# A change to a kernel

A Trainium2 kernel in Tile. Each change is traced through the code before it is run; then its result is given, and at the end why.

## The inputs

From the reference program:

~~~python
D_MODEL = 1024
BATCH = 1
SEQ = 256
DEPTH = 2
N_EVEN = (DEPTH + 1) // 2
N_ODD = DEPTH // 2
RMS_EPS = 1e-6
A_HEADS = 8
A_KV_HEADS = 2
A_HEAD_DIM = 64
A_WINDOW = 128
B_HEADS = 4
B_KEY_DIM = 64
B_VAL_DIM = 128
B_GATE_RANK = 16
B_GATE_TAU = 16.0
B_CHUNK = 64
C_HEADS = 8
C_HEAD_DIM = 128
C_BLOCK = 256
C_TOPK = 3
C_ROW_BLOCK = 128
REL_BUCKETS = 32
REL_MAX_DIST = 128
REL_HEADS = 8
MOE_GROUPS = 4
MOE_EXPERTS_PER_GROUP = 8
MOE_EXPERTS = MOE_GROUPS * MOE_EXPERTS_PER_GROUP
MOE_TOPK = 2
MOE_HIDDEN = 512
MOE_ROW_BLOCK = 128
EVEN_SPLITS = (A_HEADS * A_HEAD_DIM, A_KV_HEADS * A_HEAD_DIM, A_KV_HEADS * A_HEAD_DIM,
               B_HEADS * B_KEY_DIM, B_HEADS * B_KEY_DIM, B_HEADS * B_VAL_DIM,
               B_HEADS * B_VAL_DIM, B_GATE_RANK)
EVEN_IN = sum(EVEN_SPLITS)
EVEN_MIX = A_HEADS * A_HEAD_DIM + B_HEADS * B_VAL_DIM
ODD_MIX = C_HEADS * C_HEAD_DIM
DEPTH_2 = 1
NSA_HEADS = 8
NSA_KV_GROUPS = 2
NSA_HEAD_DIM = 64
CMP_LEN = 32
CMP_STRIDE = 16
def setup_inputs(seed=0):
    out = dict(first_inputs(seed))
    for name, value in second_inputs(seed + 1).items():
        if name != "x":
            out[name + "_2"] = value
    return out
def setup_inputs(seed=0):
    import zlib
    import numpy as np
    out = dict(_drawn_inputs(seed))
    spreads = {}
    factors = {'a_q_norm': 3.801,
     'a_k_norm': 2.677,
     'a_sinks': 3.364,
     'c_q_norm': 8.0,
     'c_k_norm': 5.949,
     'moe_b_group': 4.232,
     'moe_b_expert': 3.59,
     'attn_norm_2': 5.194,
     'cmp_pos_2': 28.352,
     'hg_norm_2': 32.728,
     'ffn_norm_2': 11.629,
     'b_grp_2': 9.439,
     'b_rtr_2': 35.191,
     'final_norm_2': 26.838}
    for name, (base, spread) in spreads.items():
        noise = np.random.default_rng([zlib.crc32(name.encode()), seed]).standard_normal(out[name].shape)
        drawn = base * np.exp(spread * noise) if base else spread * noise
        out[name] = jnp.asarray(drawn.astype(out[name].dtype))
    for name, factor in factors.items():
        out[name] = (out[name] * factor).astype(out[name].dtype)
    return out
~~~

## The kernel

This version passes the check below. Parts that the changes do not touch are left out, as marked.

~~~python
import math
from contextlib import ExitStack
import numpy as np
import concourse.bass as bass
import concourse.tile as tile
from concourse import mybir
FT = mybir.dt.float32
FR = mybir.dt.float32r
I32 = mybir.dt.int32
U32 = mybir.dt.uint32
AF = mybir.ActivationFunctionType
OP = mybir.AluOpType
# ... lines 13 to 16 left out
D = 1024
KC = D // P
# ... lines 19 to 21 left out
NEG = -1e30
E = 32
CAP = 64
RING = 9
def host_constants():
# ... lines 27 to 58 left out
    same = (i[:, None] // 64) == (i[None, :] // 64)
    c["k_gla"] = (same & (i[:, None] <= i[None, :])).astype(np.uint32)
    lv = []
    for b in (64, 32, 16, 8, 4, 2):
        blk = (i[:, None] // b) == (i[None, :] // b)
        lv.append(blk & (i[:, None] % b < b // 2) & (i[None, :] % b >= b // 2))
    lv.append(np.eye(P, dtype=bool))
# ... lines 66 to 94 left out
    add = np.where(cm, 0, NEG).astype(f)
    add[:, :, 15] = 2 * NEG
    c["k_cmp"] = np.concatenate([add.reshape(P, -1), cm.astype(f).reshape(P, -1)], 1)
# ... lines 98 to 107 left out
class Net:
    def __init__(self, tc, ctx, A, out):
# ... lines 110 to 114 left out
        self.ps = pool("ps", 8, space=PSUM)
        self.dp = pool("scratch", space=DRAM)
        self.flip = 0
        self.queue, self.live = [], {}
        self.free, self.reserve, self.wanted = RING, 0, []
# ... lines 120 to 131 left out
        self.fp = self.fb.enter_context(tc.tile_pool(name="first", bufs=1, side="right"))
        self.rb = ExitStack()
        self.rp = self.rb.enter_context(tc.tile_pool(name="rows", bufs=1, side="right"))
# ... lines 135 to 138 left out
    def slot(self, dtype=FT):
# ... lines 140 to 142 left out
        return self.ring.tile([P, 4096], dtype, name="slot", tag="slot")
    def outputs(self, c):
# ... lines 145 to 148 left out
        self.wanted.append(use)
# ... lines 150 to 156 left out
    def plan(self, key, parts, shape):
        self.queue.append((key, parts, shape))
# ... lines 159 to 162 left out
            t = self.ring.tile([P, 4096], FT, name="slot", tag="slot")
# ... lines 164 to 167 left out
    def get(self, key):
        if key not in self.live:
            self.pump()
        return self.live[key]
    def done(self, *keys, reserve=0):
        for key in keys:
            del self.live[key]
        self.release(len(keys), reserve)
    def flag(self, key, lat=0.0):
        self.flags[key] = self.now + lat
    def weave(self, *gens):
        th = [[g, self.now, ()] for g in gens]
        while th:
            best = None
            for x in th:
# ... lines 183 to 188 left out
                if best is None or r < best[0]:
# ... lines 190 to 205 left out
        return self.ps.tile(list(shape), FT, name="ps", tag="ps")
    def copy(self, out, in_, eng=None):
        if eng is None:
# ... lines 209 to 217 left out
    def mm(self, out, lhsT, rhs, start, stop):
        self.nc.tensor.matmul(out, lhsT=lhsT, rhs=rhs, start=start, stop=stop)
# ... lines 220 to 227 left out
    def setup(self):
        nc, A, c = self.nc, self.A, self.cp
        cc = c.tile([P, KC], FT, name="cc")
        nc.scalar.dma_start(cc, A["c"][0].rearrange("(p k) -> p k", k=KC))
        nc.scalar.dma_start(self.km, A["k_main"])
        self.load_x()
        self.pump()
        self.condz = self.fp.tile([P, KC, 63], FT, name="condz")
        nc.gpsimd.memset(self.condz, 0.0)
        self.rows = []
        for l in range(2):
            r = (c if l else self.rp).tile([P, D], FT, name=f"rows{l}")
            nc.gpsimd.memset(r, 0.0)
            self.rows.append(r)
            self.load_rows(l)
            if l == 0:
                nc.scalar.activation(self.condz[:, :, 31], cc, AF.Silu)
                for t in range(NT):
                    for n in range(2):
                        self.square(t, n)
        nc.scalar.dma_start(r[8:9], A["attn_norm_2"])
        nc.scalar.dma_start(r[9:10], A["ffn_norm_2"])
        self.fl = self.fp.tile([P, P], FT, name="fl")
        nc.scalar.dma_start(self.fl, A["k_flip"])
    def load_rows(self, l):
        A, r = self.A, self.rows[l]
        self.nc.scalar.dma_start(r[0:6], A["ada_b"][l].rearrange("(v n) -> v n", n=D))
        self.nc.scalar.dma_start(r[6:7], A["norm1_w"][l:l + 1])
        self.nc.scalar.dma_start(r[7:8], A["norm2_w"][l:l + 1])
# ... lines 257 to 263 stand in the diff
            for g in range(4):
# ... lines 265 to 273 stand in the diff
        mods = list(mods)
        i = 0
        for y in gen:
            yield y
            i += 1
            while at and i >= at[0]:
                at.pop(0)
                yield self.mod(*mods.pop(0))
        for m in mods:
            yield self.mod(*m)
    def bcast(self, l, v):
        sel = self.cp.tile([P, P], FT, name="sel", bufs=2)
        self.nc.vector.tensor_copy(sel, self.selc[:, v:v + 1].to_broadcast([P, P]))
        p = [self.psum(), self.psum()]
        for n in range(2):
            self.mm(p[n], sel, self.rows[l][:, 512 * n:512 * n + 512], True, True)
        return p
    def norm_coeffs(self, l, w, shift=None, scale=None):
        nc = self.nc
        p = self.psum((P, KC, 16))
        rows = self.rows[l].rearrange("v (p k) -> v k p", k=KC)
        for k in range(KC):
            self.mm(p[:, k], rows[:, k], self.selc, True, True)
        cf = self.cp.tile([P, 2, KC], FT, name="cf", bufs=2)
        nc.vector.tensor_copy(cf[:, 0], p[:, :, w])
        if scale is not None:
            nc.vector.scalar_tensor_tensor(cf[:, 0], p[:, :, scale], 1.0, cf[:, 0], op0=OP.add, op1=OP.mult)
        if shift is not None:
            nc.vector.tensor_copy(cf[:, 1], p[:, :, shift])
        self.coef = (cf[:, 0], None if shift is None else cf[:, 1])
# ... lines 304 to 307 left out
    def rstd(self, out, ssq, n):
        cols = out.shape[-1]
        self.nc.vector.tensor_scalar(out, ssq, 1.0 / n, EPS, op0=OP.mult, op1=OP.add)
# ... lines 311 to 319 left out
    def affine(self, out, p, k, eng):
        na, nb = self.coef
        a = na[:, k:k + 1]
        if eng == "a":
            if nb is None:
# ... lines 325 to 327 left out
        elif nb is None:
            self.nc.vector.tensor_scalar(out, p, a, None, op0=OP.mult)
        else:
            self.nc.vector.tensor_scalar(out, p, a, nb[:, k:k + 1], op0=OP.mult, op1=OP.add)
    def transpose_x(self, r, sink, mid=None):
# ... lines 333 to 335 left out
        if mid is not None:
            mid()
        self.warm(3)
# ... lines 339 to 364 left out
    def prep(self):
        nc = self.nc
        while self.cq and len(self.ready) < len(self.wbufs) - 1:
# ... lines 368 to 382 left out
            self.ready.append((wh, wl))
            if (c, k) == self.last[key]:
                self.done(key)
    def slab(self, act, nk, groups):
        for half in groups:
            out = None
            for k2 in range(0, nk, 2):
# ... lines 390 to 392 left out
                if out is None:
                    out = [self.psum((P, T if t is None else n)) for t, c0, n, sink in half]
                for p, (t, c0, n, sink) in zip(out, half):
                    c = slice(c0, c0 + n)
                    q = slice(0, T) if t is None else slice(P * t, P * t + P)
                    for k in range(2):
                        kk = k2 + k
                        a, b = (wh[:, k, c], wl[:, k, c]), tuple(x[:, q] for x in act[kk])
                        if t is None:
# ... lines 402 to 406 left out
                    yield ((0.65 if t is None else 1.3 * n / 512), 0.0)
# ... lines 408 to 416 left out
            def f(p):
                sl = slice(512 * n, 512 * n + 512)
                xs = self.x[:, t, sl]
                if gate:
                    tmp = self.cp.tile([P, 512], FT, name="junk", bufs=2)
                    nc.vector.tensor_mul(tmp, p, self.ga[:, sl])
                    nc.vector.tensor_add(xs, xs, tmp)
                else:
                    nc.vector.tensor_add(xs, xs, p)
                if last:
                    self.square(t, n)
# ... lines 428 to 432 left out
    def plan_rows(self, key, w, nk, grouped=False):
        n = w.shape[1]
        if grouped:
            src = w.rearrange("(g r d) n -> g d r n", g=2, d=64)
            self.plan(key, lambda t: [(t[64 * g:64 * g + 64], src[g]) for g in range(2)], [nk, n])
        else:
            src = w.rearrange("(k p) n -> p k n", p=P)
            self.plan(key, lambda t: [(t, src)], [nk, n])
# ... lines 441 to 456 left out
    def bias_tile(self, i, out, raw, after=None):
# ... lines 458 to 462 left out
        if after is not None:
# ... lines 464 to 471 left out
    def head_norm(self, pool, qk, heads, hd, tag):
        nc = self.nc
        n = heads * hd
        sq = pool.tile([P, n], FT, name="sq", tag=tag + "sq")
        ssq = pool.tile([P, heads], FT, name="hssq", tag=tag + "ssq", bufs=2)
        r = pool.tile([P, heads], FT, name="hr", tag=tag + "r", bufs=2)
        flat = qk.rearrange("p h d -> p (h d)")
        nc.vector.tensor_mul(sq, flat, flat)
        nc.vector.tensor_reduce(ssq, sq.rearrange("p (h d) -> p h d", h=heads), axis=AX.X, op=OP.add)
        self.rstd(r, ssq, hd)
        nc.vector.tensor_mul(qk, qk, r[:, :, None].to_broadcast([P, heads, hd]))
    def plan_even(self):
        A = self.A
        w = A["even_w_in"][0]
        wo = A["even_w_out"][0]
        cols = lambda key, c0, n: self.plan_cols(key, w, c0, n)
        ada = lambda *m: [self.plan_mod(*x) for x in m]
        ada((0, 0, 0), (0, 0, 1), (0, 1, 0), (0, 1, 1))
        cols("e_qa", 0, 512)
        cols("e_ka", 512, 256)
        self.ev = [[(0, 2, 0)], [(0, 2, 1)], [(0, 3, 0), (0, 3, 1)], [(0, 4, 0), (0, 4, 1)],
                   [(0, 5, 0), (0, 5, 1)], [(1, 0, 0), (1, 0, 1)], [(1, 1, 0), (1, 1, 1)]]
        ada(*self.ev[0])
        cols("e_qb", 768, 512)
        ada(*self.ev[1])
        cols("e_vb", 1280, 512)
        ada(*self.ev[2])
        cols("e_rb", 1792, 512)
        ada(*self.ev[3])
# ... lines 501 to 508 stand in the diff
        nc.scalar.dma_start(wab, A["even_w_in"][0].rearrange("(p k) n -> p k n", k=KC)[:, :, 2304:2320])
        gup = g.tile([16, 256], FT, name="gup")
        nc.scalar.dma_start(gup, A["b_gate_up"][0])
        gb = g.tile([P, 2], FT, name="gb")
        nc.scalar.dma_start(gb, A["b_gate_bias"][0].rearrange("(h p) -> p h", p=P), allow_slow_non_contiguous=True)
        self.onw = g.tile([P, P], FT, name="onw")
        nc.scalar.dma_start(self.onw, A["b_out_norm"].to_broadcast([P, P]))
        scan = g.tile([P, T], FT, name="scan")
        nc.scalar.dma_start(scan, A["k_scan"])
        mk = g.tile([P, P], U32, name="mk")
        nc.scalar.dma_start(mk, A["k_gla"])
        nw = g.tile([P, 2], FT, name="nw")
        for s in range(2):
            nc.scalar.dma_start(nw[64 * s:64 * s + 64, 0:1], A["a_q_norm"][0].rearrange("(d o) -> d o", o=1))
            nc.scalar.dma_start(nw[64 * s:64 * s + 64, 1:2], A["a_k_norm"][0].rearrange("(d o) -> d o", o=1))
        sk = g.tile([P, 8], FT, name="sk")
        nc.scalar.dma_start(sk, A["a_sinks"].to_broadcast([P, 8]))
        self.gc, self.sc_ = (wab, gup, gb, scan, mk), (nw, sk)
    def gate_split(self, g):
        wab = self.gc[0]
        wh = g.tile([P, KC, 16], FR, name="wabh")
        wl = g.tile([P, KC, 16], FR, name="wabl")
        self.nc.scalar.copy(wh, wab)
        self.nc.vector.tensor_sub(wl, wab, wh.bitcast(FT))
        self.gs_ = (wh, wl)
    def gla(self, g, q1, q2):
        nc, A = self.nc, self.A
        v2 = lambda i: q1[:, 512 * i:512 * i + 512].rearrange("p (h t) -> p h t", h=2)
# ... lines 537 to 564 left out
        nc.vector.scalar_tensor_tensor(z, e, -1.0 / 16, z, op0=OP.mult, op1=OP.add)
        for h in range(2):
            nc.vector.tensor_tensor_scan(b[:, h], scan, z[:, h], 0.0, OP.mult, OP.add)
# ... lines 568 to 600 left out
        for c in range(3):
# ... lines 602 to 607 left out
            for s in range(2):
                rr = slice(64 * s, 64 * s + 64)
                for h in range(2):
                    if c == 0:
                        nc.vector.tensor_copy(st[rr, c, h], puv[rr, h, s])
                    else:
                        nc.vector.scalar_tensor_tensor(
                            st[rr, c, h], st[rr, c - 1, h], eb[rr, h, 64 * c + 63:64 * c + 64],
                            puv[rr, h, s], op0=OP.mult, op1=OP.add)
# ... lines 617 to 676 left out
    def swa_tile(self, g, n):
        nc = self.nc
        yield ("sw", "bias")
        if True:
# ... lines 681 to 690 left out
            for r in range(4):
                for gg in range(2):
# ... lines 693 to 696 left out
                    nc.vector.tensor_tensor_reduce(sv[h], p, bias[:, h, s0:], 1.0, -3e38,
                                                   OP.add, OP.max, accum_out=mx[:, h:h + 1])
# ... lines 699 to 714 left out
            for sb in range(nb):
                pT = []
                for gg in range(2):
# ... lines 718 to 720 left out
                    pT.append(g.tile([P, 512], FT, name="pT", bufs=2))
# ... lines 722 to 731 left out
    def even(self, coeffs):
        nc = self.nc
        with self.tc.tile_pool(name="even", bufs=1, reuse_waits="tile") as g:
            self.setup()
            self.reserve = 6
            for h in range(2):
                self.mod(0, 0, h)
# ... lines 739 to 741 left out
            for h in range(2):
                self.mod(0, 1, h)
            self.norm_coeffs(0, 6, 0, 1)
            wb = [self.slot(FR), self.slot(FR)]
            self.weights([("e_qa", 8, 1), ("e_ka", 8, 1), ("e_qb", 8, 1), ("e_vb", 8, 1), ("e_rb", 8, 1),
                          ("e_oa", 4, 2), ("e_ob", 4, 2)],
# ... lines 748 to 751 left out
            sc = sa[:, 2048:].rearrange("p (h s) -> p h s", h=8)
            s1, s2 = self.slot(), self.slot()
            self.qk = g.tile([P, NT, 10, 64], FT, name="qk")
            self.va = g.tile([P, NT, P], FT, name="va")
            self.pq = [None] * 4
            def s_qb(i, p):
                self.pq[i] = p
                if i == 3:
                    self.flag("qb", 1.4)
            def s_vb(t, p):
                self.copy(self.vb[:, t], p)
                if t == 1:
                    self.flag("vb", 3.3)
            def s_rb(t, p):
                nc.scalar.activation(self.gs[:, t], p, AF.Silu)
                gv = self.gs[:, t].rearrange("p (h d) -> p h d", h=4)
                nc.gpsimd.tensor_mul(gv, gv, self.onw[:, None, :].to_broadcast([P, 4, P]))
                if t == 1:
                    self.flag("gs", 5.0)
            def s_qa(t, p):
                self.copy(self.qk[:, t, 0:8], p.rearrange("p (h d) -> p h d", h=8))
                self.flag(("qa", t), 3.3)
            def s_ka(t, p):
                self.copy(self.qk[:, t, 8:10], p[:, :P].rearrange("p (h d) -> p h d", h=2), "a")
                self.copy(self.va[:, t], p[:, P:], "v")
                self.flag(("ka", t), 2.0)
            def stream():
                yield from self.slab_tm(512, s_qa)
                self.outputs(4)
# ... lines 781 to 786 stand in the diff
                for m in self.ev[4]:
                    yield self.mod(*m)
                self.prep()
                yield (("oa", 0), ("oa", 1))
                self.release()
# ... lines 792 to 799 stand in the diff
            self.weave(self.gla(g, s1, s2), self.bias_tile(0, bias, sc), self.swa(g, bias, sc),
                       self.swa_tile(g, 1), self.swa_tile(g, 0),
                       stream())
        self.release(3, reserve=1)
    def plan_odd(self):
# ... lines 805 to 817 stand in the diff
            nw = g.tile([P, 2], FT, name="nw")
            nc.scalar.dma_start(nw[:, 0:1], A["c_q_norm"][0].rearrange("(d o) -> d o", o=1))
            nc.scalar.dma_start(nw[:, 1:2], A["c_k_norm"][0].rearrange("(d o) -> d o", o=1))
            wb = [self.slot(FR), self.slot(FR)]
            self.weights([(("o", s), 8, 1) for s in (2, 0, 4, 3, 1, 5)] + [(("oo", i), 4, 2) for i in range(2)],
                         [s[:, 2048 * i:2048 * i + 2048] for s in wb for i in range(2)])
            self.begin_mixer(self.prep)
            nc.gpsimd.tensor_scalar(nw[:, 0:1], nw[:, 0:1], 128 ** -0.5, None, op0=OP.mult)
            sa = self.slot()
            R = {}
            def use(slot):
                sb = slot()
                R["v"] = sb[:, :2048].rearrange("p (t n) -> p t n", t=NT)
                R["bias"] = sb[:, 2048:].rearrange("p (h s) -> p h s", h=8)
                self.flag("sb")
            self.wanted.append(use)
            qT, kT = ([sa[:, 2048 * j + 1024 * i:2048 * j + 1024 * i + 1024].rearrange("p (h t) -> p h t", h=4)
                       for j in range(2)] for i in range(2))
            raw = sa[:, :2048].rearrange("p (h s) -> p h s", h=8)
            def s_qk(s):
                def sink(t, p):
                    qk = g.tile([P, 4, P], FT, name="qk", bufs=4)
                    self.copy(qk, p.rearrange("p (h d) -> p h d", h=4), "a")
                    self.head_norm(g, qk, 4, P, "od")
                    self.qkt[s, t] = qk
                    self.flag(("qk", s, t), 7.5)
                return sink
            def s_v(s):
                def sink(t, p):
# ... lines 847 to 861 left out
            def head(h):
# ... lines 863 to 872 left out
                for n in range(NT):
                    nc.vector.tensor_tensor_reduce(sc[:, rng[n]], p[:, rng[n]], R["bias"][:, h, (0 if n else P):], 1.0,
                                                   -3e38, OP.add, OP.max, accum_out=mx[:, n:n + 1])
# ... lines 876 to 899 left out
            def stream():
                yield from self.slab_tm(512, s_qk(2))
                yield from self.mix(self.slab_tm(512, s_qk(0)), 8, self.od[0])
                self.outputs(8)
                yield from self.mix(self.slab_tm(512, s_v(4)), 8, self.od[1])
                yield self.gate_coeffs(1, 2)
                yield from self.mix(self.slab_tm(512, s_qk(3)), 8, self.od[2])
                yield from self.mix(self.slab_tm(512, s_qk(1)), 8, self.od[3])
                yield from self.mix(self.slab_tm(512, s_v(5)), 8, self.od[4])
                self.release()
                coeffs()
# ... lines 911 to 922 left out
    def plan_second(self):
# ... lines 924 to 934 left out
        self.plan_rows("brn", A["w_br_nsa_2"][0], 4)
        self.plan_rows("brh", A["w_br_hg_2"][0], 4)
        self.plan_rows(("so", 0), A["w_out_2"][0][:512], 4)
        self.plan_rows(("so", 1), A["w_out_2"][0][512:], 4)
# ... lines 939 to 1040 left out
    def nsa_attn(self, g, s):
# ... lines 1042 to 1048 left out
        for n in range(NT):
# ... lines 1050 to 1068 left out
            for b in range(2):
                mx = g.tile([P, 8], FT, name="mx", bufs=2)
                den = g.tile([P, 8], FT, name="den", bufs=2)
                for j in range(4):
                    for par in range(2):
# ... lines 1074 to 1077 left out
                        nc.vector.tensor_tensor_reduce(s[:, b, h, s0:], p, cau[:, s0:], 1.0, -3e38,
                                                       OP.add, OP.max, accum_out=mx[:, h:h + 1])
# ... lines 1080 to 1085 left out
                if b == 0:
                    nc.vector.tensor_reduce(dc, sc, axis=AX.X, op=OP.add)
# ... lines 1088 to 1125 left out
    def hgrn(self, g, s1, s2, s3):
# ... lines 1127 to 1159 left out
        nc.vector.tensor_scalar(om, lb, -1.0, 1.0, op0=OP.mult, op1=OP.add)
        yield (0.2, 0.0)
        yield ("f",)
        for h in range(4):
            nc.vector.tensor_scalar(f[:, h], f[:, h], om[:, h:h + 1], lb[:, h:h + 1], op0=OP.mult, op1=OP.add)
        nc.vector.tensor_scalar(k, f, -1.0, 1.0, op0=OP.mult, op1=OP.add)
        nc.scalar.activation(f, f, AF.Ln)
        yield (0.0, 2.5)
        for h in range(4):
            nc.vector.tensor_tensor_scan(b[:, h], scan, f[:, h], 0.0, OP.mult, OP.add)
# ... lines 1170 to 1181 left out
        def expo(i, B):
            h = B // 2
            bv, ev = chunk(b, B), chunk(exs[i], B)
            ref = bv[:, :, h - 1:h].to_broadcast([P, 4 * T // B, h])
            nc.gpsimd.tensor_sub(ev[:, :, :h], ref, bv[:, :, :h])
            nc.vector.tensor_sub(ev[:, :, h:], bv[:, :, h:], ref)
# ... lines 1188 to 1192 left out
        for lv, B in enumerate(levels):
            h = B // 2
            i = (lv + 1) % 2
            ev, mv = chunk(exs[i], B), chunk(mixs[i], B)
            if lv + 1 < len(levels):
                expo(1 - i, levels[lv + 1])
            nc.vector.tensor_mul(mv[:, :, :h], chunk(k, B)[:, :, :h], ev[:, :, :h])
            nc.vector.tensor_mul(mv[:, :, h:], chunk(q, B)[:, :, h:], ev[:, :, h:])
# ... lines 1201 to 1221 left out
        for c in range(3):
# ... lines 1223 to 1228 left out
            else:
                for h in range(4):
                    nc.vector.scalar_tensor_tensor(st[:, c, h], st[:, c - 1, h], dec[:, h, c:c + 1],
                                                   p[:, P * h:P * h + P], op0=OP.mult, op1=OP.add)
# ... lines 1233 to 1261 left out
    def second(self, coeffs):
        nc, tc = self.nc, self.tc
        with tc.tile_pool(name="sec", bufs=1, reuse_waits="tile") as g:
# ... lines 1265 to 1340 left out
                    def f(p):
                        m = self.mg[:, base + c]
                        nc.vector.tensor_mul(m, m, p)
                        if base:
                            m0 = self.mg[:, c]
                            nc.vector.tensor_add(m, m, m0)
                            nc.scalar.copy(self.mx[0][:, c], m)
                            nc.vector.tensor_sub(self.mx[1][:, c], m, self.mx[0][:, c].bitcast(FT))
# ... lines 1349 to 1351 left out
            def stream():
# ... lines 1353 to 1366 left out
                    yield from self.slab_fm(4, s_mg(j))
                self.release()
                yield from branch(self.o[:2], 0)
                self.prep()
                yield ("hg",)
                sm = self.slot(FR)
                self.mx = [sm[:, 2048 * i:2048 * i + 2048].rearrange("p (c t) -> p c t", c=8) for i in range(2)]
                yield from branch(self.o[2:], 8)
                coeffs()
                yield (5.0, 0.0)
                m = [(self.mx[0][:, k], self.mx[1][:, k]) for k in range(8)]
                yield from self.out_half(g, m[:4], False)
                yield from self.out_half(g, m[4:], False, True)
            self.weave(self.nsa_prep(g), self.nsa_attn(g, sc), self.hgrn(g, s1, s2, s3), stream())
        self.release(5, reserve=1)
    def plan_moe(self, l):
        _, w1, w3, w2, _ = self.moe_args(l)
        for p in range(E // 2):
            for nm, w, kk in (("g", w1, KC), ("u", w3, KC), ("d", w2, 4)):
                for s in range(2):
                    src = w[2 * p + s].rearrange("(p k) n -> p k n", k=kk)
                    self.plan((l, nm, 2 * p + s), lambda t, src=src: [(t, src)], [kk, w.shape[2]])
    def router(self, l):
        nc = self.nc
        wg, bg, we, be = self.moe_args(l)[0]
        wr = self.cp.tile([P, KC, 36], FT, name="wr", tag="wr")
        br = self.cp.tile([P, 36], FT, name="br", tag="br")
        nc.gpsimd.dma_start(wr[:, :, 0:4], wg.rearrange("(p k) n -> p k n", k=KC), allow_slow_non_contiguous=True)
        nc.gpsimd.dma_start(wr[:, :, 4:36], we.rearrange("(p k) n -> p k n", k=KC), allow_slow_non_contiguous=True)
# ... lines 1396 to 1402 stand in the diff
            for k in range(KC):
# ... lines 1404 to 1410 stand in the diff
            m = g.tile([P, NT], FT, name="m" + nm)
            oh = g.tile([P, NT, n], FT, name="oh" + nm)
            i = g.tile([P, NT], FT, name="i" + nm)
            bc = lambda a: a[:, :, None].to_broadcast([P, NT, n])
            tb = tie[:, None, :].to_broadcast([P, NT, n])
            nc.vector.tensor_reduce(m, v, axis=AX.X, op=OP.max)
            nc.vector.tensor_tensor(oh, v, bc(m), op=OP.is_lt)
            nc.vector.scalar_tensor_tensor(oh, oh, 64.0, tb, op0=OP.mult, op1=OP.add)
            nc.vector.tensor_reduce(i, oh, axis=AX.X, op=OP.min)
            nc.vector.tensor_tensor(oh, tb, bc(i), op=OP.is_equal)
            return m, oh
        gm, goh = first_max(gl, 4, self.tie4, "g")
        em = g.tile([P, NT, 4, 8], FT, name="em")
        gb = goh[:, :, :, None].to_broadcast([P, NT, 4, 8])
        nc.vector.tensor_mul(em, el.rearrange("p t (g e) -> p t g e", g=4), gb)
        ei = g.tile([P, NT, 8], FT, name="ei")
        nc.vector.tensor_reduce(ei, em.rearrange("p t g e -> p t e g"), axis=AX.X, op=OP.add)
        m1, o1 = first_max(ei, 8, self.tie8, "1")
        nc.vector.scalar_tensor_tensor(ei, o1, -3e38, ei, op0=OP.mult, op1=OP.add)
        m2, o2 = first_max(ei, 8, self.tie8, "2")
        mk = g.tile([P, NT, E], FT, name="mk")
        v4 = lambda a: a.rearrange("p t (g e) -> p t g e", g=4)
        r4 = lambda a: a[:, :, None, :].to_broadcast([P, NT, 4, 8])
        ob = g.tile([P, NT, 8], FT, name="ob")
        nc.vector.tensor_add(ob, o1, o2)
        nc.vector.tensor_mul(v4(mk), gb, r4(ob))
        p = self.psum((P, NT, E))
        self.mm(p[:, 0], self.ltri, mk[:, 0], True, True)
        self.mm(p[:, 1], self.ones, mk[:, 0], True, False)
        self.mm(p[:, 1], self.ltri, mk[:, 1], False, True)
        rk = g.tile([P, NT, E], FT, name="rk")
        nc.vector.scalar_tensor_tensor(rk, p, 1.0, mk, op0=OP.add, op1=OP.mult)
        nc.vector.tensor_scalar(rk, rk, -1.0, None, op0=OP.add)
        wt = g.tile([P, NT, E], FT, name="wt")
        ti = g.tile([1, 1], I32, name="ti")
        def finish():
            ge = g.tile([P, NT, 4], FT, name="ge")
            pg = g.tile([P, NT], FT, name="pgr")
            top = g.tile([P, 1], FT, name="top")
            nc.vector.tensor_reduce(top, rk.rearrange("p t e -> p (t e)"), axis=AX.X, op=OP.max)
            p = self.psum((1, P))
            self.mm(p, top, self.ident, True, True)
            nc.vector.tensor_sub(m2, m2, m1)
            nc.scalar.activation(m2, m2, AF.Exp)
            nc.vector.tensor_sub(ge, gl, gm[:, :, None].to_broadcast([P, NT, 4]))
            nc.scalar.activation(ge, ge, AF.Exp)
            tm = g.tile([1, 1], FT, name="tm")
            nc.vector.tensor_reduce(tm, p, axis=AX.X, op=OP.max)
            nc.vector.tensor_copy(ti, tm)
            nc.vector.tensor_scalar(m1, m2, 1.0, None, op0=OP.add)
            nc.vector.tensor_reduce(pg, ge, axis=AX.X, op=OP.add)
            nc.vector.tensor_mul(m1, m1, pg)
            nc.vector.reciprocal(m1, m1)
            nc.vector.tensor_mul(m2, m2, m1)
            ow = g.tile([P, 2, NT, 8], FT, name="ow")
            for i, (o, m) in enumerate(((o1, m1), (o2, m2))):
# ... lines 1467 to 1473 stand in the diff
            self.mm(p[:, :476], self.ident, self.km, True, True)
    def overflow(self, g, hT, rk, wt, ti, w1, w3, w2, gate):
        nc, tc = self.nc, self.tc
        wd = self.dp.tile([E, P, NT], FT, name="wd", tag="wd")
        rv = nc.values_load(ti, min_val=0, max_val=T, skip_runtime_bounds_check_because="rank < T")
        with tc.If(rv >= CAP):
            wv = g.tile([P, NT, E], FT, name="wv")
            nc.vector.tensor_scalar(wv, rk, float(CAP), None, op0=OP.is_ge)
            nc.vector.tensor_mul(wv, wv, wt)
            nc.gpsimd.dma_start(wd.rearrange("e p t -> p t e"), wv, allow_slow_non_contiguous=True)
            with tc.For_i(0, E, 1) as e:
                wc = g.tile([P, NT], FT, name="wc")
                nc.scalar.dma_start(wc, wd[bass.ds(e, 1)].rearrange("e p t -> (e p) t"))
                ho = g.tile([P, 4, T], FT, name="y")
                chunk = lambda tag: g.tile([P, 512], FT, name=tag)
                for hc in range(4):
                    pp = [self.psum((P, T)), self.psum((P, T))]
                    for j in range(2):
                        c0 = P * hc + 64 * j
                        for p, w, tag in zip(pp, (w1, w3), ("hh", "ht")):
                            c = chunk(tag).rearrange("p (k n) -> p k n", k=KC)
                            nc.scalar.dma_start(c, w[bass.ds(e, 1)].rearrange("e (p k) n -> (e p) k n", k=KC)
                                                [:, :, c0:c0 + 64])
                            for k in range(KC):
                                self.mm(p[64 * j:64 * j + 64], c[:, k], hT[:, k], k == 0, k == KC - 1)
                    nc.scalar.activation(ho[:, hc], pp[0], AF.Silu)
                    nc.vector.tensor_mul(ho[:, hc], ho[:, hc], pp[1])
                for nq in range(8):
                    c = chunk(("hh", "ht")[nq % 2]).rearrange("p (k n) -> p k n", k=4)
                    nc.scalar.dma_start(c, w2[bass.ds(e, 1)].rearrange("e (k p) n -> (e p) k n", p=P)
                                        [:, :, P * nq:P * nq + P])
                    for t in range(NT):
                        p = self.psum((P, P))
                        for hc in range(4):
                            self.mm(p, ho[:, hc, P * t:P * t + P], c[:, hc], hc == 0, hc == 3)
                        tmp = g.tile([P, 512], FT, name="sg", bufs=2)
                        nc.vector.tensor_scalar(tmp[:, :P], p, wc[:, t:t + 1], None, op0=OP.mult)
                        if gate:
# ... lines 1512 to 1518 stand in the diff
            s = self.slot()
            hT = s[:, :2 * D].rearrange("p (k q) -> p k q", k=KC)
            h = s[:, 2 * D:].rearrange("p (t k q) -> p t k q", t=NT, k=KC)
            r = self.x_rstd()
            def to_hT(k0, p):
                for k in range(2):
                    self.affine(hT[:, k0 + k], p[:, k], k0 + k, "av"[k0 // 2 % 2])
            self.transpose_x(r, to_hT)
# ... lines 1527 to 1533 stand in the diff
            def gather(p, mid=None):
                u = g.tile([P, NT, 2, CAP], FT, name="u", bufs=2)
                nc.vector.tensor_tensor(u, self.iota[:, None, None, :].to_broadcast([P, NT, 2, CAP]), bc(rk, p),
                                        op=OP.is_equal)
                if mid is not None:
                    mid()
                xg = g.tile([P, KC, P], FT, name="xg")
                m = 4 if p else 2
                for k0 in range(0, KC, m):
                    ps = self.psum((P, P * m))
                    for k in range(m):
                        for t in range(NT):
                            self.mm(ps[:, P * k:P * k + P], h[:, t, k0 + k], u[:, t], t == 0, t == NT - 1)
                    for k in range(m):
                        self.affine(xg[:, k0 + k], ps[:, P * k:P * k + P], k0 + k, "av"[k0 // m % 2])
                st["xg", p], st["u", p] = xg, u
            def gather_w(p):
                uw = g.tile([P, NT, 2, CAP], FT, name="uw", bufs=2)
                nc.vector.tensor_mul(uw, st["u", p], bc(wt, p))
                ps = self.psum((P, T))
                for t in range(NT):
                    self.tr(ps[:, P * t:P * t + P], uw[:, t].rearrange("p a s -> p (a s)"))
                pg = g.tile([P, T], FT, name="pg", bufs=2)
                self.copy(pg, ps, "a")
                st["pg", p] = pg
            def up(p):
                pp = []
                for nm in "gu":
                    ps = self.psum()
                    ws = [self.get((l, nm, 2 * p + s)) for s in range(2)]
# ... lines 1564 to 1567 left out
                    self.done(*[(l, nm, 2 * p + s) for s in range(2)])
                    pp.append(ps)
# ... lines 1570 to 1574 left out
                st["hh", p] = hh
            def down(p):
                ps = self.psum()
                for k in range(4):
                    self.tr(ps[:, P * k:P * k + P], st["hh", p][:, k])
                ht = g.tile([P, 512], FT, name="ht").rearrange("p (k s) -> p k s", k=4)
                self.copy(ht, ps.rearrange("p (k s) -> p k s", k=4), "v")
                ws = [self.get((l, "d", 2 * p + s)) for s in range(2)]
                y = g.tile([P, D], FT, name="y")
                for n in range(2):
                    ps = self.psum()
                    for k in range(4):
                        for s in range(2):
                            self.mm(ps[64 * s:64 * s + 64], ht[:, k, 64 * s:64 * s + 64],
                                    ws[s][:, k, 512 * n:512 * n + 512], k == 0, k == 3)
                    sl = slice(512 * n, 512 * n + 512)
                    if gate:
                        nc.vector.tensor_mul(y[:, sl], ps, self.ga[:, sl])
                    else:
                        self.copy(y[:, sl], ps)
                self.done(*[(l, "d", 2 * p + s) for s in range(2)])
                st["y", p] = y
            def combine(p):
                for t in range(NT):
                    for n in range(2):
                        ps = self.psum()
                        sl = slice(512 * n, 512 * n + 512)
                        self.mm(ps, st["pg", p][:, P * t:P * t + P], st["y", p][:, sl], True, True)
                        nc.vector.tensor_add(self.x[:, t, sl], self.x[:, t, sl], ps)
                        if p == NP - 1:
                            self.square(t, n)
            gather(0, finish)
            self.pump()
            self.overflow(g, hT, rk, wt, ti, w1, w3, w2, gate)
            for p in range(NP):
                if p == NP - 1:
                    self.reserve += slots
                if p == NP - 1:
                    combine(p - 1)
# ... lines 1614 to 1619 stand in the diff
                else:
                    if p:
                        combine(p - 1)
                    gather(p + 1)
                    gather_w(p + 1)
                down(p)
                if p == NP - 2:
                    coeffs()
            combine(NP - 1)
    def moe_args(self, l):
        A = self.A
        if l < 2:
            return ((A["moe_w_group"][l], A["moe_b_group"][l:l + 1], A["moe_w_expert"][l], A["moe_b_expert"][l:l + 1]),
                    A["moe_w1"][l], A["moe_w3"][l], A["moe_w2"][l], True)
        return ((A["w_grp_2"][0], A["b_grp_2"], A["w_rtr_2"][0], A["b_rtr_2"]),
                A["w_gate_2"][0], A["w_up_2"][0], A["w_down_2"][0], False)
    def load_x(self):
        for t in range(NT):
            self.nc.sync.dma_start(self.x[:, t], self.A["x"][0, P * t:P * t + P])
    def final(self):
        nc = self.nc
        s = self.slot()
        w, o = s[:, :D], s[:, 2 * D:].rearrange("p (t d) -> p t d", t=NT)
        nc.sync.dma_start(w, self.A["final_norm_2"].rearrange("(o n) -> o n", o=1).to_broadcast([P, D]))
        r = self.x_rstd()
        for t in range(NT):
            for n in range(2):
                sl = slice(512 * n, 512 * n + 512)
                if n:
                    nc.vector.scalar_tensor_tensor(o[:, t, sl], self.x[:, t, sl], r[:, t:t + 1], w[:, sl],
                                                   op0=OP.mult, op1=OP.mult)
                else:
                    nc.scalar.activation(o[:, t, sl], self.x[:, t, sl], AF.Copy, scale=r[:, t:t + 1])
                    nc.gpsimd.tensor_mul(o[:, t, sl], o[:, t, sl], w[:, sl])
                (nc.scalar, nc.sync)[n].dma_start(self.out[0, P * t:P * t + P, sl], o[:, t, sl])
def body(tc, A, out):
    with ExitStack() as ctx:
        ctx.enter_context(tc.manual_schedule())
        n = Net(tc, ctx, A, out)
        n.plan_even()
        n.plan_moe(0)
        n.plan_odd()
        n.plan_moe(1)
# ... lines 1663 to 1673 stand in the diff
        def start1():
# ... lines 1675 to 1684 stand in the diff
    "a_k_norm", "a_sinks", "b_gate_up", "b_gate_bias", "b_out_norm", "odd_w_in", "odd_w_out", "c_q_norm",
    "c_k_norm", "moe_w_group", "moe_b_group", "moe_w_expert", "moe_b_expert", "moe_w1", "moe_w3", "moe_w2",
    "attn_norm_2", "w_in_2", "w_cmp_k_2", "w_cmp_v_2", "cmp_pos_2", "hg_lb_logits_2", "hg_norm_2",
    "w_br_nsa_2", "w_br_hg_2", "w_out_2", "ffn_norm_2", "w_grp_2", "b_grp_2", "w_rtr_2", "b_rtr_2",
    "w_gate_2", "w_up_2", "w_down_2", "final_norm_2",
]
def kernel(**inputs):
    import concourse.bacc as bacc
    from concourse.bass_utils import run_bass_kernel_spmd
    nc = bacc.Bacc("TRN2", target_bir_lowering=False, num_devices=1)
    arrays = {k: np.ascontiguousarray(inputs[k]) for k in INPUTS}
    arrays.update(host_constants())
    A = {k: nc.dram_tensor(k, a.shape, mybir.dt.from_np(a.dtype), kind="ExternalInput").ap()
         for k, a in arrays.items()}
    out = nc.dram_tensor("out", (1, T, D), FT, kind="ExternalOutput").ap()
    with tile.TileContext(nc) as tc:
        body(tc, A, out)
    r = run_bass_kernel_spmd(nc, [arrays], core_ids=[0])
    return r.results[0]["out"]
~~~

## The check

Each version is built for the chip and then run in the instruction-level simulator with its race detector on. The run must end, and the outputs must be finite and agree with the reference within bounds. A version can fail by a data race, a semaphore race, a deadlock, NaN or inf, wrong values, a read of memory that it has not written, or a refusal by the build. The simulator fills memory that was never written with NaN and refuses most reads of bytes that still belong to an earlier tile. Tile gives a tile its slot at its first write; tiles of one tag take their slots in the order in which the code first writes them, while other ready work may be reordered; a deadlock over slots is found when the kernel is built.

## Change 1, to the kernel above

~~~diff
--- before.py
+++ after.py
@@ -257,7 +257,7 @@
     def plan_mod(self, l, v, h):
         src = self.A["ada_w"][l].rearrange("(p k) n -> p k n", k=KC)[:, 4 * h:4 * h + 4, v * D:(v + 1) * D]
         self.plan(("ada", l, v, h), lambda t: [(t, src)], [4, D])
-    def mod(self, l, v, h):
+    def mod(self, l, v, h, late=None):
         p = [self.psum(), self.psum()]
         w = self.get(("ada", l, v, h))
         for n in range(2):
@@ -265,9 +265,14 @@
                 self.mm(p[n][32 * g:32 * g + 32, :], self.condz[:, 4 * h + g, 31 - v:63 - v],
                         w[:, g, 512 * n:512 * n + 512], True, True)
         self.done(("ada", l, v, h))
-        for n in range(2):
-            r = self.rows[l][:, 512 * n:512 * n + 512]
-            self.nc.vector.tensor_add(r, r, p[n])
+        def add():
+            for n in range(2):
+                r = self.rows[l][:, 512 * n:512 * n + 512]
+                self.nc.vector.tensor_add(r, r, p[n])
+        if late is None:
+            add()
+        else:
+            late.append(add)
         return (1.8, 0.0)
     def mix(self, gen, total, mods):
         at = [(i + 1) * total // (len(mods) + 1) for i in range(len(mods))]
@@ -501,8 +506,8 @@
         ada(*self.ev[4])
         self.plan_rows("e_oa", wo[:512], 4, grouped=True)
         ada(*self.ev[5])
+        self.plan_rows("e_ob", wo[512:], 4)
         ada(*self.ev[6])
-        self.plan_rows("e_ob", wo[512:], 4)
     def even_setup(self, g):
         nc, A = self.nc, self.A
         wab = g.tile([P, KC, 16], FT, name="wab")
@@ -781,6 +786,7 @@
                 yield from self.mix(self.slab_tm(256, s_ka), 8, self.ev[0])
                 yield from self.mix(self.slab_fm(4, s_qb), 16, self.ev[1])
                 yield self.gate_coeffs(0, 2)
+                self.router(0)
                 yield from self.mix(self.slab_tm(512, s_vb), 8, self.ev[2])
                 yield from self.mix(self.slab_tm(512, s_rb), 8, self.ev[3])
                 self.release()
@@ -792,8 +798,6 @@
                 yield from self.mix(self.out_half(g, [(self.o[0][:, r], self.o[1][:, r]) for r in range(4)], True), 8, self.ev[5])
                 coeffs()
                 yield (2.0, 0.0)
-                for m in self.ev[6]:
-                    yield self.mod(*m)
                 self.prep()
                 yield ("ob",)
                 yield from self.out_half(g, [(self.o[2][:, r], self.o[3][:, r]) for r in range(4)], True, True)
@@ -805,13 +809,15 @@
         A = self.A
         w = A["odd_w_in"][0]
         wo = A["odd_w_out"][0]
-        self.od = [[(1, 2, 0)], [(1, 2, 1)], [(1, 3, 0), (1, 3, 1)], [(1, 4, 0), (1, 4, 1)], [(1, 5, 0), (1, 5, 1)]]
+        self.od = [[(1, 2, 0)], [(1, 2, 1)], [(1, 3, 0), (1, 3, 1)], [(1, 4, 0), (1, 4, 1)], [], [(1, 5, 0), (1, 5, 1)]]
         for s, m in zip((2, 0, 4, 3, 1, 5), [[]] + self.od):
             self.plan_cols(("o", s), w, 512 * s, 512)
             for x in m:
                 self.plan_mod(*x)
         self.plan_rows(("oo", 0), wo[:512], 4)
         self.plan_rows(("oo", 1), wo[512:], 4)
+        for x in self.od[5]:
+            self.plan_mod(*x)
     def odd(self, coeffs):
         nc, A, tc = self.nc, self.A, self.tc
         with tc.tile_pool(name="odd", bufs=1, reuse_waits="tile") as g:
@@ -1396,7 +1402,7 @@
         nc.gpsimd.dma_start(br[:, 0:4], bg.to_broadcast([P, 4]))
         nc.gpsimd.dma_start(br[:, 4:36], be.to_broadcast([P, 32]))
         self.wr, self.br = wr, br
-    def route(self, g, hT):
+    def route(self, g, hT, mods):
         nc = self.nc
         p = self.psum((P, NT, 36))
         for t in range(NT):
@@ -1404,7 +1410,10 @@
                 self.mm(p[:, t], hT[:, k, P * t:P * t + P], self.wr[:, k], k == 0, k == KC - 1)
         lg = g.tile([P, NT, 36], FT, name="lg")
         nc.vector.tensor_add(lg, p, self.br[:, None, :].to_broadcast([P, NT, 36]))
-        self.warm(5)
+        late = []
+        for m in mods:
+            self.mod(*m, late)
+        self.warm(1 if mods else 5)
         gl = lg[:, :, 0:4]
         el = lg[:, :, 4:36]
         def first_max(v, n, tie, nm):
@@ -1467,7 +1476,7 @@
                 nc.vector.tensor_mul(ow[:, i], o, m[:, :, None].to_broadcast([P, NT, 8]))
             nc.vector.tensor_add(ow[:, 0], ow[:, 0], ow[:, 1])
             nc.vector.tensor_mul(v4(wt), gb, r4(ow[:, 0]))
-        return rk, wt, ti, finish
+        return rk, wt, ti, finish, late
     def warm(self, n):
         p = self.psum()
         for i in range(n):
@@ -1512,7 +1521,7 @@
                             nc.vector.tensor_mul(tmp[:, :P], tmp[:, :P], self.ga[:, P * nq:P * nq + P])
                         xs = self.x[:, t, P * nq:P * nq + P]
                         nc.vector.tensor_add(xs, xs, tmp[:, :P])
-    def moe(self, l, start, coeffs, slots):
+    def moe(self, l, mods, start, coeffs, slots):
         nc, tc = self.nc, self.tc
         _, w1, w3, w2, gate = self.moe_args(l)
         with tc.tile_pool(name="moe", bufs=1, reuse_waits="tile") as g:
@@ -1527,7 +1536,7 @@
             xv = self.x.rearrange("q t (p k) -> q t k p", k=KC)
             nc.scalar.activation(h[:, 0], xv[:, 0], AF.Copy, scale=r[:, 0:1])
             nc.gpsimd.tensor_scalar(h[:, 1], xv[:, 1], r[:, 1:2], None, op0=OP.mult)
-            rk, wt, ti, finish = self.route(g, hT)
+            rk, wt, ti, finish, late = self.route(g, hT, mods)
             NP = E // 2
             st = {}
             bc = lambda a, p: a[:, :, 2 * p:2 * p + 2, None].to_broadcast([P, NT, 2, CAP])
@@ -1614,6 +1623,8 @@
                 up(p)
                 if p == 0:
                     gather_w(0)
+                    for f in late:
+                        f()
                     start()
                 if p == NP - 1:
                     self.release()
@@ -1663,11 +1674,11 @@
         n.plan_second()
         n.plan_moe(2)
         n.reserve = 3
-        n.even(lambda: (n.norm_coeffs(0, 7, 3, 4), n.router(0)))
+        n.even(lambda: n.norm_coeffs(0, 7, 3, 4))
         def start0():
             n.gate_coeffs(0, 5)
             n.router(1)
-        n.moe(0, start0, lambda: n.norm_coeffs(1, 6, 0, 1), 4)
+        n.moe(0, n.ev[6], start0, lambda: n.norm_coeffs(1, 6, 0, 1), 4)
         n.odd(lambda: n.norm_coeffs(1, 7, 3, 4))
         n.rb.close()
         pre = ctx.enter_context(tc.tile_pool(name="pre", bufs=1))
@@ -1675,10 +1686,10 @@
             n.gate_coeffs(1, 5)
             n.router(2)
             n.second_setup(pre)
-        n.moe(1, start1, lambda: n.norm_coeffs(1, 8), 7)
+        n.moe(1, n.od[5], start1, lambda: n.norm_coeffs(1, 8), 7)
         n.fb.close()
         n.second(lambda: n.norm_coeffs(1, 9))
-        n.moe(2, lambda: None, lambda: None, 0)
+        n.moe(2, (), lambda: None, lambda: None, 0)
         n.final()
 INPUTS = [
     "x", "c", "rel_bias", "ada_w", "ada_b", "norm1_w", "norm2_w", "even_w_in", "even_w_out", "a_q_norm",
~~~

### Trace

1. The hunks, in order.
- `mod`: gains `late`; the two `tensor_add(r, r, p[n])` become a closure, run at once or deferred. Touches two `ps` tiles per call and `rows[l]`.
- `plan_even`: `e_ob` is queued ahead of `ev[6]`. Touches ring tag `slot`.
- `even.stream`: `router(0)` moves up behind `gate_coeffs(0, 2)`. Touches tags `wr`, `br`.
- `even.stream`: the `ev[6]` mods are removed.
- `plan_odd`: `od[4]` is empty; `(1,5,0),(1,5,1)` become `od[5]`, queued after `("oo", 1)`.
- `route`: runs `mods` with `late`; `warm(5)` becomes `warm(1)` when mods exist; returns `late`.
- `moe`: takes `mods`; runs the closures at `p == 0`, after `gather_w(0)` and before `start()`.
- `body`: `moe(0)` gets `ev[6]`, `moe(1)` gets `od[5]`, `moe(2)` gets `()`.

2. How many PSUM tiles does a deferred mod hold? The pool is `pool("ps", 8, space=PSUM)`, and every `psum()` returns tag `"ps"`, so there are 8 slots, each padded to a bank. `mod` takes `p = [self.psum(), self.psum()]`, two tiles whose column slices are 512 fp32 wide, a bank each. A tile is released only after its last reader, here the deferred add. `ev[6]` is `[(1, 1, 0), (1, 1, 1)]` and `od[5]` also has two entries, so 4 banks stay held from `route` to the `late` loop. That leaves 4 rotating slots.

3. PSUM allocations in `moe(0)` from `route` through `gather(0, finish)`, in code order, with a slot taken at first write:
- A, the logits `(P, NT, 36)`, last read by `tensor_add(lg, ...)`.
- M1 to M4, the mods, held.
- W, from `warm(1)`, written only by TensorE.
- R, the ranks `(P, NT, E)`, read by the `scalar_tensor_tensor` into `rk`.
- F, from `finish` inside `gather(0, finish)`, `(1, P)`, read by the reduce into `tm`.
- G0 to G3: `m = 2` for `p == 0`, so `k0` runs 0, 2, 4, 6, each read by `affine` straight after.

All readers of A, W, R, F and G are issued before any deferred add and do not depend on one. These tiles rotate through the 4 free slots with no cycle.

4. Does the `overflow` block fit while 4 banks are held? It is traced between `gather(0, finish)` and the loop, inside `tc.If` and `tc.For_i`. Trip `hc = 0` takes `pp`, two tiles, both released after the Silu and the `tensor_mul`. Trips 1 to 3 repeat this. The second loop takes one `(P, P)` tile per `(nq, t)`, read at once by `tensor_scalar`. The need is 2 banks at a time against 4 free. M1 to M4 are written before the block and read after it, never inside it. How the builder carries live pool tiles over a conditional block is something the Trainium skill does not say. On the count alone there is room.

5. Then `up(0)` and `gather_w(0)`. `up` takes one bank each for `"g"` and `"u"` and keeps both in `pp` until the lines that form `hh`, which are left out. Live tiles number 4 + 2 = 6. `gather_w(0)` takes one more, read by `copy(pg, ps, "a")`, at most 7 of 8. The adds follow and free M1 to M4 before `gate_coeffs` in `start0` needs banks. The adds wait only on the mod matmuls, which wait only on slots freed in step 3, so no wait closes on itself.

6. Do the matmul flags survive the long hold? Each mod matmul has `start=True, stop=True` on partitions `32*g:32*g+32`. The Trainium skill page "PSUM — Partial Sum Buffer" states that a first matmul clears bits only in its own bank and written quadrants and leaves data alone. No other tile shares M1 to M4's banks while they are live, and all four quadrants are written before the add reads `p[n]` whole. The data stays intact.

7. Ring order in the first half. `get` pumps when a key is not live, so consumption should broadly follow queue order. The queue now reads `e_oa`, `ev[5]`, `e_ob`, `ev[6]`, then `(0,"g",0)` and onward. `even` uses `e_oa` with `ev[5]`, then `e_ob`; `route` uses `ev[6]`; `up(0)` then uses the expert weights. The orders match. In `moe`, `s = self.slot()` is taken first and the two ada keys need at most two more of the 9 slots. Each is returned by `done` inside `mod`, after its matmuls are issued. The bodies of `pump`, `release` and `slot` are left out, so the effect of `reserve` is not counted here.

8. Ring order in `plan_odd`. `zip((2, 0, 4, 3, 1, 5), [[]] + self.od)` stops at six pairs: `[]`, `od[0]`, `od[1]`, `od[2]`, `od[3]`, `od[4] = []`. So `od[5]` is not queued in the loop and is queued exactly once after `("oo", 1)`, ahead of `plan_moe(1)`. In `odd.stream`, `mix(..., 8, self.od[4])` gets an empty list: `at = []`, the `while` never fires, and the slab passes through. Queue and use agree.

9. Are `rows[1]` readers still behind their adds?
- `(1,1,*)` lands on partition row 1: `condz[..., 31 - v:63 - v]` puts column 31 at offset `v`. Its reader is `norm_coeffs(1, 6, 0, 1)`, run at `p == NP - 2 = 14` of `moe(0)`, after the adds at `p == 0`.
- `start0` calls `gate_coeffs(0, 5)`, which concerns layer 0, finished by `ev[4]`.
- `(1,5,*)` is needed by `gate_coeffs(1, 5)` in `start1`, and `for f in late: f()` stands directly before `start()`.
- `norm_coeffs(1, 7, 3, 4)` in `odd` now runs before the row-5 adds but copies only columns 7, 4 and 3.

Each value is complete when it is read.

10. Pool lifetimes. `condz` lives in `fp`, closed by `n.fb.close()` after `moe(1)`, and `moe(2)` has no mods. `rows[1]` comes from `c` because `l` is 1, so `n.rb.close()` before `moe(1)` frees only `rows[0]`. No mod reads a released tile.

11. The moved `router(0)`. It writes `wr` and `br` from DRAM on the GpSimd queue, with no earlier user of those tags, and `route` reads them later. `router(1)` takes the same tags in `start0`, after `route(0)` has issued its reads, so it waits for their release. Only the timing changes.

12. The closure and the call. `self.mod(*m, late)` passes `late` as the fourth argument. Each `add` binds its own call's `p` and `l`. The add has one SBUF input, one PSUM input and an fp32 SBUF output, all starting at partition 0, which is legal on VectorE. Its neighbours on that engine, the `uw` multiply and the copy into `sel` in `gate_coeffs`, do not read `rows[1]`; the matmuls of `gate_coeffs(1, 5)`, which read it, get Tile's dependency. With `mods = ()`, `late` is empty and `warm(5)` stands. `warm(1)` feeds no result.

13. Weighing. No printed line gives a fault that is certain. The riskiest new access is the deferred read of M1 to M4, held across `overflow`. `pool("ps", 8, ...)` closes it: 4 banks are held and at most 3 more are live at once. The remaining possible failures are a slot deadlock at build over the conditional block, or in the unprinted ring accounting. The version is expected to pass.

Verdict before the run: it passes the check (chance of passing: 66 in 100).

### Result

The version deadlocked.

~~~text
DeadlockException: Deadlock detected!
Tile ps_1588 (needed by I-1568, BassTileConditionalBlock from kernel.py::1488) is waiting for a slot of tag 'ps' (without tag= or offset=, a tile's tag is its name) of pool 'ps' (bufs=8); only 4 of that tag's slots are held (by ps_1438, ps_1439, ps_1450, ps_1451), but this control-flow block can't start until as many are free as its body uses.
If the tiles on a line above must be live at the same time, raise bufs= for their tag or give some of them another tag.
  line 1711, in kernel: with tile.TileContext(nc) as tc:
~~~

## Trying a fix

The message says that I-1568, the conditional block in `overflow`, cannot start: only `ps_1438`, `ps_1439`, `ps_1450` and `ps_1451` hold slots of tag `ps`, and the other four of `bufs=8` are too few. Those four are the two banks of each `ev[6]` mod. Step 4 counted two banks live at once, but the builder wants as many slots free as the body uses, before entry; `hc` alone makes eight `psum()` tiles. The deferred adds release the four, yet `for f in late: f()` stands after `self.overflow(...)`, and `tc.manual_schedule()` in `body` keeps that written order on each engine, so block and adds wait on each other. That placement is the fault, and `moe(1)` with `od[5]` repeats it. A repair has to trace the adds before the block; directly before the call keeps them behind the routing and `gather(0, finish)`.

~~~diff
--- before.py
+++ after.py
@@ -1615,4 +1615,6 @@
             gather(0, finish)
             self.pump()
+            for f in late:
+                f()
             self.overflow(g, hT, rk, wt, ti, w1, w3, w2, gate)
             for p in range(NP):
@@ -1624,6 +1626,4 @@
                 if p == 0:
                     gather_w(0)
-                    for f in late:
-                        f()
                     start()
                 if p == NP - 1:
~~~

The adds wait only on mod matmuls, ahead of them in the trace, so all four banks come free before the block, for layers 0 and 1 alike. The rows are then complete earlier than before, still ahead of `gate_coeffs(1, 5)` and `norm_coeffs(1, 6, 0, 1)`. Between `route` and `gather` four slots rotate, as counted in step 3. The remaining risk is a hidden deadlock over the ring, whose accounting is left out; a pass is likely. Chance of passing: 85 in 100.

The patched version passed the check.

The run confirms that with the adds traced before `overflow` the build completes and the check passes; the patched version was not run on a chip. The patch cures the fault for the check, in `moe(0)` and `moe(1)`. It gives up deferring the adds past `overflow`, `up(0)` and `gather_w(0)`. "The adds wait only on mod matmuls" is false: `tensor_add(r, r, p[n])` also follows earlier accesses to `rows[1]`. "A repair has to trace the adds before the block" is too strong: the message also offers another tag, whose banks would have to come out of `ps`, since its 8 slots are all the PSUM banks.

## Why change 1 failed

The rule is the build's own, as its message states it: a control-flow block claims at entry all the slots its body uses. The body declares 4×2 + 8×2 = 24 `ps` tiles; its demand is not printed, but is more than four and likely all eight. The same block stands in the original kernel. There `mod` added at once, and no printed `ps` tile had a reader beyond the block.

On a chip. The build stops while the instructions are being ordered, so no program exists and nothing reaches a chip.

The trace in hindsight. Step 4 asked the right question and closed it wrongly: "The need is 2 banks at a time against 4 free … On the count alone there is room." It assumed that the block takes its slots one by one while its body runs, as straight-line code does, although it left the builder's rule open. Tile schedules an `If` as one unit.

Step 5's "no wait closes on itself" is false, because under `tc.manual_schedule()` the adds come after the block and the block waits on their releases. Its "The adds wait only on the mod matmuls" also leaves out the earlier accesses to `rows[1]`, and its "which wait only on slots freed in step 3" leaves out the `ada` weights that the mod matmuls read.

Step 13's "`pool("ps", 8, ...)` closes it" is false. That step named the build deadlock as a leftover risk and still forecast a pass.

Step 9's "lands on partition row 1" is incomplete. The `32 * g` slices put the values on partitions 1, 33, 65 and 97.

To carry over. When a change defers the last reader of a pool tile, check whether a control-flow block, such as a `tc.If`, that allocates from the same tag lies between the write and that reader. Compare the free slots with what the block claims at entry, not with the peak number of tiles live inside its body.
